# A change to a kernel

A Trainium2 kernel in raw Bass. Each change is traced through the code before it is run; then its result is given, and at the end why.

## The inputs

From the reference program:

~~~python
D_MODEL = 1024
BATCH = 1
SEQ = 256
DEPTH = 2
MEM_TOKENS = 256
GRID_W = 64
A_HEADS = 4
A_HEAD_DIM = D_MODEL // 8
A_WIDTH = A_HEADS * A_HEAD_DIM
A_CONV = 5
A_CHUNK = 128
B_HEADS = 8
B_HEAD_DIM = D_MODEL // 16
B_WIDTH = B_HEADS * B_HEAD_DIM
NA_ROWS = 8
NA_COLS = 16
C_HEADS = 8
C_HEAD_DIM = D_MODEL // 16
C_WIDTH = C_HEADS * 2 * C_HEAD_DIM
Q_BLOCK = 128
X_HEADS = 4
X_HEAD_DIM = D_MODEL // X_HEADS
FFN_HIDDEN = -(-8 * D_MODEL // (3 * 256)) * 256
ROPE_THETA = 10000.0
LN_EPS = 1e-5
DEEPNORM_ALPHA = (2 * DEPTH) ** 0.25
DEEPNORM_BETA = (8 * DEPTH) ** -0.25
N_EVEN = (DEPTH + 1) // 2
N_ODD = DEPTH // 2
EVEN_IN = 4 * A_WIDTH + 4 * A_HEADS + 3 * B_WIDTH
STATE_NEG = -1e30
CTX_LEN = 256
HEAD_DIM = 64
GROUP_W = D_MODEL // 4
N_HEADS = GROUP_W // HEAD_DIM
N_KV_HEADS = N_HEADS // 2
GQ = N_HEADS // N_KV_HEADS
KV_W = N_KV_HEADS * HEAD_DIM
IN_W = 5 * GROUP_W + 2 * (GROUP_W + 2 * KV_W)
SHORT_CONV = 3
CONF_CONV = 31
WINDOW = 128
N_EXPERTS = 16
EPS = 1e-6
def setup_inputs(seed=0):
    out = dict(first_inputs(seed))
    for name, value in second_inputs(seed + 1).items():
        if name != "x":
            out[name + "_2"] = value
    return out
def setup_inputs(seed=0):
    import zlib
    import numpy as np
    out = dict(_drawn_inputs(seed))
    spreads = {}
    factors = {'even_rpb': 8.0,
     'odd_lambda': 7.376,
     'odd_subln_g': 7.491,
     'ada_b_2': 3.68,
     'norm1_g_2': 8.0,
     'norm2_g_2': 45.183,
     'conv_b_b_2': 64.0,
     'conv_ln_g_2': 200.0,
     'conv_ln_b_2': 200.0,
     'sink_2': 8.0,
     'q_norm_g_2': 189.024,
     'k_norm_g_2': 64.0,
     'final_g_2': 200.0,
     'conv_b_w_2': 3.478}
    for name, (base, spread) in spreads.items():
        noise = np.random.default_rng([zlib.crc32(name.encode()), seed]).standard_normal(out[name].shape)
        drawn = base * np.exp(spread * noise) if base else spread * noise
        out[name] = __import__('jax').numpy.asarray(drawn.astype(out[name].dtype))
    for name, factor in factors.items():
        out[name] = (out[name] * factor).astype(out[name].dtype)
    return out
~~~

## The kernel

This version passes the check below. Parts that the changes do not touch are left out, as marked.

~~~python
import math
from contextlib import ExitStack
import numpy as np
import concourse.bass as bass
from concourse import mybir
F32 = mybir.dt.float32
F32R = mybir.dt.float32r
ALU = mybir.AluOpType
ACT = mybir.ActivationFunctionType
AX = mybir.AxisListType
P = 128
D = 1024
KC = D // P
SEQ = 256
T2 = SEQ // P
DEPTH = 2
A_HEADS, A_CONV = 4, 5
A_W = 512
B_HEADS, B_W = 8, 512
# ... lines 20 to 41 left out
COLS = {}
# ... lines 43 to 48 left out
CONSTS = {}
# ... lines 50 to 55 left out
NCONST = _at
EVENTS = ("const_in", "ident_in", "cols_in", "gate_b_in", "gate_w_in", "sink_in", "x_in", "mem_in", "ctx_in", "nab_in", "ln_row_in", "final_row_in", "xT", "proj",
          "var", "rstd", "x_ready", "x2", "conv", "silu", "gate_abs", "gate_exp", "gate_ln1", "gate_ln",
# ... lines 59 to 65 stand in the diff
        m = mat.rearrange("(c p) n -> p c n", p=P)
        for h in range(0, kc, UK):
            units.append((key + (h // UK,), m[:, h:min(h + UK, kc), n0:n1]))
    def matrix(key, mat, kc=KC):
# ... lines 70 to 81 left out
    for layer in range(DEPTH):
# ... lines 83 to 97 left out
    for layer in range(DEPTH):
# ... lines 99 to 117 left out
    def mark(self, kind, key, n=1):
        self.count[kind] = self.count.get(kind, 0) + n
        assert (kind, key) not in self.seen, (kind, key)
# ... lines 121 to 123 left out
def build(nc, w, out, table, stop=None):
# ... lines 125 to 130 left out
    for key, _ in units:
        unit_at[key] = n
        n += 1 if key[0] != "experts" else len(moe_units(key[1])) * (NE // experts_per_group(key[1]))
    with ExitStack() as ctx:
# ... lines 135 to 149 left out
        xT, xT_r = both("xT", [P, KC, 2 * SEQ])
# ... lines 151 to 157 left out
        aff = sb("aff", [P, T2, 2, 32])
# ... lines 159 to 162 left out
        def con(name):
            at, n = CONSTS[name]
            return const[:, at:at + n]
        def col(name, i=0, n=1):
            return cols[:, COLS[name][0] + i:COLS[name][0] + i + n]
        def area(at, *shape, of=arena):
            n = int(np.prod(shape))
            v = of[:, at:at + n]
            if len(shape) == 1:
                return v
            names = "abcd"[:len(shape)]
            return v.rearrange(f"p ({' '.join(names)}) -> p {' '.join(names)}", **dict(zip(names, shape)))
        ident = con("ident")
# ... lines 176 to 210 left out
        y_lo = area(6144, 4, 2 * SEQ)
        y_hi = xT[:, 4:8, :]
        qk = area(8192, 8, 2 * SEQ)
        xhat = area(8192, 4, D)
        v2 = area(12288, 4, 2, P)
# ... lines 216 to 221 stand in the diff
        btmp = area(2048, 2, 512)
        scT = con("mlmask")[:, 0:256].rearrange("p (c s) -> p c s", c=KC)
        mods_rows = [con("mlmask")[:, 256:768], con("sel4")]
        mods_all = con("mlmask")[:, 768:960].rearrange("p (l k s) -> p l k s", l=DEPTH, k=48)
        diag = area(2048, KC, P)
# ... lines 227 to 231 left out
        moe_x, moe_tmp = area(0, KC, P), area(1024, KC, P)
        moe_h, moe_hT = area(2048, D), area(3072, KC, P)
        moe_y, moe_g = area(6144, D), area(7168, 4 * P)
        moe_pick, moe_pick_g = area(7680, 4, P), area(12288, 4, P)
# ... lines 236 to 242 stand in the diff
        S = {k: sem(k) for k in EVENTS}
        MOE = ("pick", "xg_full", "xt", "g_full", "g_sb", "blocks", "halves", "silu", "hid", "ht_full", "ht_sb", "y_sb",
               "sum_full", "sum_free", "one", "one2", "loads")
        M = [{k: sem(f"moe{layer}_{k}") for k in MOE} for layer in range(DEPTH)]
# ... lines 247 to 253 left out
        pool_step = sem("pool_step")
        def signal(kind, key, n=1):
            marks.mark(kind, key, n)
            return S[kind], n
        def after(kind, key):
            return S[kind], marks.value(kind, key)
# ... lines 260 to 270 left out
        def full(key):
            b, n = fills[key]
            return bank_full[b], n
        def freed(key):
            return bank_free[fills[key][0]], 1
        def bank_of(key):
            return bank[fills[key][0]]
        block = ctx.enter_context(nc.Block())
        def unit(stage, i, q, k, scale, v, y, keys=256, bias=None, sink_at=None, size=512, parts=None):
# ... lines 280 to 282 left out
        na_units = [unit("na", h, [half(b_qkT, h // 2, h % 2)], [[half(b_qkT, 4 + h // 2, h % 2)]], 64 ** -0.5,
                         [b_v[:, kb, 64 * h:64 * h + 64] for kb in range(2)],
                         [(y1T[64 * (h % 2):64 * (h % 2) + 64, 4 + h // 2, :], 64 * (h % 2))],
                         bias=nab[:, :, h, :], parts=[tuple(v[64 * (h % 2):64 * (h % 2) + 64, 4 + h // 2] for v in (x_hi, y1_lo))]) for h in range(B_HEADS)]
# ... lines 287 to 315 left out
        QK_AT = dict(cq0=0, cq1=1, ck0=2, ck1=3, dq0=4, dq1=5, dk0=6, dk1=7)
# ... lines 317 to 322 left out
        def _(pe):
# ... lines 324 to 390 left out
            def project_rows2(key, src, tiles):
                wb = w_block(key)
                for t in tiles:
                    b = dense_bank(key + ("out", t))
                    for c in range(KC):
                        mm = pe.matmul(b[:, :], src(c, t), wb(c), start=(c == 0), stop=(c == KC - 1))
                    mm.then_inc(*filled_now(key + ("out", t)))
                read(key, 2)
# ... lines 399 to 411 left out
            def scores(u):
                parts = 1 if u["keys"] == 256 else 2
                for part in range(parts):
                    b = open_bank(("s",) + u["key"] + (part,), 4 + u["n"] % 2 if parts == 1 else (4, 2)[u["n"] % 2] + part)
                    for t in (range(2) if parts == 1 else [part]):
                        for kb in range(len(u["k"])):
                            at = 256 * (t if parts == 1 else kb)
# ... lines 419 to 464 left out
            for kind in range(2):
                g = dense_bank(("gates", kind))
                for d in range(2):
                    for c in range(KC):
                        at = slice(8 * kind + 4 * d, 8 * kind + 4 * d + 4)
# ... lines 470 to 476 left out
            for kind in range(2):
                for d in range(2):
                    for t in range(2):
                        at = 4 * (4 * kind + 2 * d + t)
# ... lines 481 to 538 left out
            for layer in range(DEPTH):
                if layer == 1:
# ... lines 541 to 578 left out
                    pe.wait_ge(*after("y_lo", ("diff", C_HEADS - 1)))
                    out_proj(("odd_out",))
                n0 = 3 * layer
                if layer == 0:
                    pe.wait_ge(*after("xT", ("mem", T2 - 1, 1)))
# ... lines 584 to 588 left out
                pe.wait_ge(*after("xT", (n0, T2 - 1, 1)))
# ... lines 590 to 600 left out
                pe.wait_ge(*after("xT", (n0 + 1, T2 - 1, 1)))
# ... lines 602 to 616 left out
            for layer in range(DEPTH):
                seqs = 2 if layer == 0 else 1
                n_tok = SEQ * seqs
                tiles = range(2 * seqs)
                def gate_rows_of(kind):
                    for s in range(seqs):
                        pe.wait_ge(*after("diag", (layer, kind, s)))
                        for h in range(2):
                            b = dense_bank(("gbc", layer, kind, s, h))
                            pe.matmul(b[:, :], con("ones"), diag[:, 4 * h:4 * h + 4, :].rearrange("p a b -> p (a b)"),
                                      start=True, stop=True).then_inc(*filled_now(("gbc", layer, kind, s, h)))
                def hidden_T(kind, ts, use=None):
# ... lines 629 to 635 left out
                        if use and c >= 3:
                            use(c - 3)
                    if use:
# ... lines 639 to 645 stand in the diff
                    b = dense_bank(("c", layer, name))
                    for c in range(KC):
                        mm = pe.matmul(b[:, 0:n_tok], wb(c)[:, at:at + P], xT[:, c, 0:n_tok], start=(c == 0), stop=(c == KC - 1))
# ... lines 649 to 664 left out
                def square_sums2(names):
                    for name in names:
# ... lines 667 to 670 left out
                        pe.matmul(b[:, 0:n], con("blk64"), sq[:, i, 0:n], start=True, stop=True).then_inc(*filled_now(("qss", layer, name)))
                def rotations(names):
                    for name in names:
                        pe.wait_ge(*(after("proj", ("qk", layer, name)) if name[0] == "c" else after("rms", ("qk", layer, name))))
                        b = open_bank(("rot2", layer, name), 6 + int(name[2]))
                        pe.matmul(b[:, 0:SEQ], con("rot16"), qk[:, QK_AT[name], 0:SEQ], start=True, stop=True)\
                          .then_inc(*filled_now(("rot2", layer, name)))
                for blk, n0, n1 in IN2_BLOCKS:
                    wb = w_block(("in2", layer, blk))
                    if blk in "dc":
                        for i in range(2):
                            chunk(f"{blk}q{i}", wb, P * i)
                        if blk == "c":
                            square_sums2(("dq0", "dq1"))
                        keys(blk + "k", wb, 2 * P)
# ... lines 686 to 699 stand in the diff
                    b = dense_bank(("u", layer, tp))
                    for t in range(2):
                        for c in range(2):
# ... lines 703 to 705 left out
                pe.wait_ge(*after("u_norm", (layer, seqs - 1)))
                for c in range(2):
                    b = dense_bank(("ub", layer, c))
# ... lines 709 to 723 stand in the diff
                    for t in tiles:
                        mm = pe.matmul(logits[:, NE * t:NE * t + NE], xT[:, c, P * t:P * t + P], router[:, layer, c, :],
                                       start=(c == t == 0), stop=(c == KC - 1 and t == tiles[-1]))
                    return mm
                hidden_T(1, tiles, router_chunk)
                pe.wait_ge(*after("aff", layer))
                R = 32 * (seqs - 1) + NE
                b = dense_bank(("affT", layer))
# ... lines 732 to 737 stand in the diff
                    mm = pe.transpose(b[:, 64 * t:64 * t + R], picked[0:R, P * t:P * t + P], ident[0:R, 0:R])
                mm.then_inc(*filled_now(("posT", layer)))
                m, G, order = M[layer], experts_per_group(layer), moe_units(layer)
# ... lines 741 to 746 left out
                with pe.Fori(0, NE // G) as i:
# ... lines 748 to 774 left out
                    for nb in range(2):
                        pe.wait_ge(m["hid"], 2 * i + 1 + nb)
                        product(2 * nb, bank[2 * nb], moe_x)
                        product(2 * nb + 1, bank[2 * nb + 1], moe_x)
                    for nb in range(2):
                        pe.wait_ge(m["hid"], 2 * i + 3 + nb)
# ... lines 781 to 796 left out
        def _(sp):
# ... lines 798 to 811 left out
            for key, view in units:
# ... lines 813 to 816 left out
                if key[0] == "experts":
# ... lines 818 to 820 left out
                    def load(k, expert):
                        name, nb, h, j = order[k % U]
# ... lines 823 to 825 left out
                    def slot_free(k, i):
                        bi, h = (k - RING) // (2 * G), (k - RING) // G % 2
                        sp.wait_ge(m["blocks" if h else "halves"], i * 6 + bi + 1)
                        sp.sem_inc(m["loads"], 1)
# ... lines 830 to 853 left out
            for t in range(T2):
                sp.wait_ge(*after("x_ready", (5 if stop else "final", t)))
            sp.dma_start(out[0].rearrange("(t p) d -> p t d", p=P), x[:, 0:2, :]).then_inc(*signal("out_dma", 0, 16))
            sp.wait_ge(*after("out_dma", 0))
        @block.gpsimd
        def _(pool):
# ... lines 860 to 862 left out
            pool.dma_start(router[:, :, :, :].rearrange("p l c e -> p (l c) e"), w["router_w_2"].rearrange("l (c p) e -> p (l c) e", p=P))\
                .then_inc(*signal("router_in", 0, 16))
            def norm_rows_in(i):
                if i == 0:
                    pool.wait_ge(*after("oT", ("na", B_HEADS - 1)))
                else:
                    for t in range(T2):
                        pool.wait_ge(*after("x_ready", (i - 1, t)))
# ... lines 871 to 875 left out
            at = {place_of("even_out", 0, 0): 0, place_of("mem_q", 0, 0, 0): 1, place_of("gate", 0, 0, 0): 2,
# ... lines 877 to 891 left out
            if stop:
                return
# ... lines 894 to 899 stand in the diff
        @block.scalar
        def _(act):
            steps = [0]
            def link(ins):
                steps[0] += 1
                ins.then_inc(act_step, 1)
                act.wait_ge(act_step, steps[0])
            def copy_T(key, dst, func=ACT.Copy):
                act.wait_ge(*full(key))
                n = dst.shape[1]
                act.activation(dst, bank_of(key)[:, :].rearrange("p (a b) -> p a b", a=n), func)\
                   .then_inc(*freed(key))
            split, hold = [0], [len(split_units)]
            def split_through(n):
                while split[0] < min(n + 1, hold[0]):
# ... lines 915 to 921 left out
                    act.activation(hi_of(u)[:, 0:kc, 0:n_col], ring[:, slot, 0:kc, 0:n_col], ACT.Copy).then_inc(*signal("w_hi", u))
# ... lines 923 to 930 left out
            def evac(key, dst, func=ACT.Copy, a=None):
# ... lines 932 to 940 left out
                act.sem_inc(*freed(key))
                if projected and key == last_out[block_key]:
                    follow(block_key)
            def done(kind, key):
                act.sem_inc(*signal(kind, key))
            def to_T(key, event, dst, t):
                for h in range(2):
                    act.wait_ge(*full(key + (h,)))
                    act.activation(dst[:, 4 * h:4 * h + 4, t * P:t * P + P], bank_of(key + (h,))[:, :].rearrange("p (a b) -> p a b", a=4),
                                   ACT.Copy).then_inc(*signal("xT_hi", event + (h,)))
            def roots(i, *blocks):
                for n, block_key in enumerate(blocks):
                    follow(block_key, last=n < len(blocks) - 1)
                for t in range(T2):
                    act.wait_ge(*after("var", (i, t)))
                    act.activation(std[:, t:t + 1], mv[:, t, 1:2], ACT.Sqrt).then_inc(*signal("rstd", (i, t)))
                if i == 0:
                    act.wait_ge(*after("zero", "scT"))
# ... lines 959 to 965 left out
            def exps(u, scale_in=True):
# ... lines 967 to 971 left out
                for t in range(2):
                    if u["bias"] is None:
# ... lines 974 to 976 left out
                        scale = u["scale"]
                    else:
                        src, scale = pr[:, t, :], 1.0
# ... lines 980 to 1052 left out
            for layer in range(DEPTH):
                if layer == 1:
# ... lines 1055 to 1076 left out
                    def diff_exps(u):
                        act.wait_ge(*after("nmax", u["key"]))
                        for m in range(2):
                            for t in range(2):
                                key = ("s",) + u["key"] + (m,)
                                link(act.activation(diff_probs(u, m)[:, t, :], bank_of(key)[:, 256 * t:256 * t + 256], ACT.Exp,
                                                    bias=small[:, u["n"] % 2, 2 * m + t:2 * m + t + 1], scale=u["scale"],
# ... lines 1084 to 1104 left out
                    for h in range(C_HEADS):
                        act.wait_ge(*after("oT", ("diff", h)))
                        act.activation(x_hi[:, h], y1T[:, h, :], ACT.Copy).then_inc(*signal("y_hi", ("diff", h)))
# ... lines 1108 to 1136 left out
                for k in range(FC // 2):
# ... lines 1138 to 1144 left out
                    act.sem_inc(*freed(key))
                    done("silu", (layer, k))
                    if key == last_out[key[:-2]]:
                        follow(("gate", layer, b))
                        follow(("up", layer, b))
                        for i in range(2 * b, k + 1):
# ... lines 1151 to 1153 left out
                            act.activation(hi, hT[:, c:c + 2, :], ACT.Copy).then_inc(*signal("h_hi", (layer, i)))
# ... lines 1155 to 1164 left out
            if stop:
                return
            def squares_of(layer, kind, ts):
# ... lines 1168 to 1175 stand in the diff
                        act.wait_ge(*after("x2", (0 if layer == 1 else DEPTH - 1, 1, t)))
                    ins = act.activation(xhat[:, t, :], x[:, t, :], ACT.Square, accum_out=mv[:, t, 0:1])
                ins.then_inc(*signal("ssq_act", (layer, kind)))
            for layer in range(DEPTH):
                seqs = 2 if layer == 0 else 1
                n_tok = SEQ * seqs
                tiles = range(2 * seqs)
                def gate_rows_of(kind):
                    for s in range(seqs):
                        for h in range(2):
                            if kind == 1 and s == 0 and h == 0:
                                for t in tiles:
                                    act.wait_ge(*after("x2", (layer, 0, t)))
                            evac(("gbc", layer, kind, s, h), g_row[:, s, 512 * h:512 * h + 512])
                    done("gates_bc", (layer, kind))
                def norm_rows(kind, ts):
                    squares_of(layer, kind, ts)
                    act.wait_ge(*after("ssq2", (layer, kind)))
                    act.activation(std[:, 0:len(ts)], mv[:, 0:len(ts), 1], ACT.Sqrt).then_inc(*signal("rstd", ("n2", layer, kind)))
                def hidden_T(kind, ns):
                    for c in range(KC):
                        act.wait_ge(*full(("h", layer, kind, c)))
                        for s in range(ns):
                            ins = act.activation(xT[:, c, SEQ * s:SEQ * s + SEQ], bank_of(("h", layer, kind, c))[:, SEQ * s:SEQ * s + SEQ],
                                                 ACT.Identity, bias=shift(layer, kind)[:, c, s:s + 1], scale=gain[:, kind, c, s:s + 1])
                        link(ins)
# ... lines 1202 to 1208 stand in the diff
                    evac(("c", layer, f"bv{i}"), sig[:, i, 0:n_tok])
                    done("u_in", (layer, "v", i))
# ... lines 1211 to 1220 stand in the diff
                    done("proj", ("qk", layer, name))
                def squares(names):
                    for name in names:
                        n, i = n_tok if name[1] == "q" else 2 * SEQ, int(name[2])
                        act.wait_ge(*(after("u_in2", (layer, i)) if name[1] == "q" else full(("qss", layer, f"dq{i}"))))
                        act.activation(sq[:, i, 0:n], qk[:, QK_AT[name], 0:n], ACT.Square).then_inc(*signal("sq", (layer, name)))
                def roots(names):
                    for name in names:
                        n, i = n_tok if name[1] == "q" else 2 * SEQ, int(name[2])
                        act.wait_ge(*after("ssq", ("qk", layer, name)))
                        act.activation(qvar[:, i, 0:n], qvar[:, i, 0:n], ACT.Sqrt).then_inc(*signal("rstd", ("qk", layer, name)))
# ... lines 1232 to 1241 left out
                evac(("c", layer, "cv"), v2[:, :, 0, :])
                done("proj", ("v2", layer, "cv"))
                roots(("dk0", "dk1"))
# ... lines 1245 to 1266 stand in the diff
                    act.wait_ge(m["g_full"], i + 1)
                    n = P * len(tiles)
                    act.activation(moe_g[:, 0:n], bank[6][:, 0:n], ACT.Copy).then_inc(m["g_sb"], 1)
                    for nb in range(2):
                        act.wait_ge(m["blocks"], 6 * i + 2 * nb + 1)
                        act.activation(moe_silu[:, nb, :], bank[2 * nb][:, :], ACT.Silu).then_inc(m["silu"], 1)
                    for nb in range(2):
                        act.wait_ge(m["ht_full"], 2 * i + nb + 1)
                        act.activation(moe_hT[:, 4 * nb:4 * nb + 4, :].rearrange("p a b -> p (a b)"), bank[7][:, :], ACT.Copy)\
                           .then_inc(m["ht_sb"], 1)
                    for nb in range(2):
                        act.wait_ge(m["blocks"], 6 * i + 5 + nb)
                        act.activation(moe_y[:, 512 * nb:512 * nb + 512], bank[4 + nb][:, :], ACT.Copy).then_inc(m["y_sb"], 1)
            squares_of("final", 0, range(T2))
            act.wait_ge(*after("ssq2", ("final", 0)))
            act.activation(std[:, 0:2], mv[:, 0:2, 1], ACT.Sqrt).then_inc(*signal("rstd", "final"))
        @block.vector
        def _(dve):
            steps = [0]
            def link(ins):
                steps[0] += 1
                ins.then_inc(dve_step, 1)
                dve.wait_ge(dve_step, steps[0])
            def done(kind, key):
                dve.sem_inc(*signal(kind, key))
            def drop(key):
                dve.sem_inc(*freed(key))
            def ada_T(l, g):
# ... lines 1295 to 1297 left out
                at = COLS["ada_b"][0] + 48 * l + 16 * g
                bias = cols[:, at:at + 16].rearrange("p (j q) -> p j q", j=4).unsqueeze(3).to_broadcast([P, 4, 4, 2])
# ... lines 1300 to 1302 left out
            def residual_norm(i, key):
# ... lines 1304 to 1311 left out
                for t in range(T2):
                    link(dve.bn_aggr(mv[:, t, :], stats[:, t, :, :].rearrange("p a b -> p (a b)")))
                    dve.tensor_scalar(mv[:, t, 1:2], mv[:, t, 1:2], LN_EPS, None, ALU.add).then_inc(*signal("var", (i, t)))
                for t in range(T2):
# ... lines 1316 to 1320 left out
                    dve.tensor_tensor(x[:, t, :], x[:, t, :], ln_row[:, 1, :], ALU.add).then_inc(*signal("x_ready", (i, t)))
            def rest_T(key, event, hi, lo, t):
                for h in range(2):
                    dve.wait_ge(*after("xT_hi", event + (h,)))
                    src = bank_of(key + (h,))[:, :].rearrange("p (a b) -> p a b", a=4)
                    at = (slice(None), slice(4 * h, 4 * h + 4), slice(t * P, t * P + P))
# ... lines 1327 to 1332 left out
            def maxima(u):
# ... lines 1334 to 1337 left out
                for part in range(parts):
                    key = ("s",) + u["key"] + (part,)
                    dve.wait_ge(*full(key))
                    ts = slice(0, 2) if parts == 1 else slice(part, part + 1)
# ... lines 1342 to 1344 left out
                        link(dve.scalar_tensor_tensor(pr[:, ts, 0:n], src[:, :, 0:n], u["scale"], u["bias"][:, ts, :], ALU.mult, ALU.add))
                        if n < u["keys"]:
                            link(dve.tensor_scalar(pr[:, ts, n:], src[:, :, n:], u["scale"], None, ALU.mult))
# ... lines 1348 to 1350 left out
                scale = u["scale"] if u["bias"] is None else 1.0
                if u["sink"] is not None:
                    if scale != 1.0:
                        link(dve.tensor_scalar(small[:, m, 6:8], small[:, m, 6:8], scale, None, ALU.mult))
                        scale = 1.0
# ... lines 1356 to 1497 left out
            for layer in range(DEPTH):
                n0 = 3 * layer
                if layer == 1:
# ... lines 1501 to 1518 left out
                        dve.tensor_tensor(dst, dst, rcos[:, c % 2, :], ALU.add).then_inc(*signal("rope_out", c))
# ... lines 1520 to 1526 left out
                        link(dve.tensor_scalar(small[:, m, 0:4], small[:, m, 12:16], -u["scale"], None, ALU.mult))
# ... lines 1528 to 1558 left out
                    for h in range(C_HEADS):
                        dve.wait_ge(*after("y_hi", ("diff", h)))
                        dve.tensor_tensor(y1_lo[:, h], y1T[:, h, :], x_hi[:, h], ALU.subtract).then_inc(*signal("y_lo", ("diff", h)))
# ... lines 1562 to 1581 left out
                ada_T(layer, 2)
                residual_norm(n0 + 2, ("down", layer))
                if layer == 0:
# ... lines 1585 to 1597 stand in the diff
                        ins = dve.scalar_tensor_tensor(xhat[:, t, :], x[:, t, :], 1.0, x[:, t, :], ALU.mult, ALU.mult,
                                                       accum_out=mv[:, t, 0:1])
                link(ins)
                dve.wait_ge(*after("ssq_act", (layer, kind)))
                dve.tensor_scalar(mv[:, 0:len(ts), 1], mv[:, 0:len(ts), 0], 1.0 / D, EPS, ALU.mult, ALU.add)\
                   .then_inc(*signal("ssq2", (layer, kind)))
# ... lines 1604 to 1610 left out
            dve.wait_ge(*after("x_ready", (5, 1)))
            dve.wait_ge(*after("ctx_in", 0))
            dve.wait_ge(*after("sink_in", 0))
            for layer in range(DEPTH):
                seqs = 2 if layer == 0 else 1
                n_tok = SEQ * seqs
                tiles = range(2 * seqs)
                for kind, name in enumerate(("n1", "n2")):
                    sc = mods_all[:, layer, 24 * kind + 8:24 * kind + 16, :]
                    n = col(name, 8 * layer, 8).unsqueeze(2).to_broadcast([P, KC, 2])
                    ins = dve.scalar_tensor_tensor(gain[:, kind], sc, 1.0, n, ALU.add, ALU.mult)
# ... lines 1622 to 1635 stand in the diff
                    a, b = (v[:, i, 0:n_tok].rearrange("p (s k) -> p s k", k=SEQ) for v in (sig, sq))
                    link(dve.tensor_tensor(u_pad[:, i, 0:seqs, PAD_B:PAD_B + SEQ], a, b, ALU.mult))
                    done("u_in2", (layer, i))
                for i in range(2):
                    y = sig[:, i, 0:n_tok].rearrange("p (s k) -> p s k", k=SEQ)
                    at = 62 * layer + i
                    link(dve.tensor_scalar(y, u_pad[:, i, 0:seqs, 0:SEQ], col("conv_b", at), col("conv_bb", 2 * layer + i), ALU.mult, ALU.add))
# ... lines 1643 to 1649 stand in the diff
                        dve.wait_ge(*full(key))
                        link(dve.tensor_scalar(qvar[:, i, 0:n], bank_of(key)[:, 0:n], 1.0 / HD, EPS, ALU.mult, ALU.add))
                        drop(key)
                        done("ssq", ("qk", layer, name))
                    for i, name in enumerate(names):
                        n = n_tok if name[1] == "q" else 2 * SEQ
                        dve.wait_ge(*after("rstd", ("qk", layer, name)))
                        link(dve.reciprocal(qvar[:, i, 0:n], qvar[:, i, 0:n]))
# ... lines 1658 to 1686 stand in the diff
                    for t in range(2):
                        link(dve.bn_stats(stats[:, 2 * tp + t, 0, :], bank_of(key)[:, 256 * t:256 * t + 256]))
                        link(dve.bn_aggr(mv[:, 2 * tp + t, :], stats[:, 2 * tp + t, 0, :]))
                dve.tensor_scalar(mv[:, 0:len(tiles), 1], mv[:, 0:len(tiles), 1], EPS, None, ALU.add).then_inc(*signal("uvar", layer))
# ... lines 1691 to 1704 left out
                for nb in range(2):
                    for t in tiles:
# ... lines 1707 to 1710 left out
                        xs = x[:, t, 512 * nb:512 * nb + 512]
                        link(dve.tensor_tensor(xs, xs, btmp[:, n % 2, :], ALU.add))
                        n += 1
# ... lines 1714 to 1720 stand in the diff
                dve.wait_ge(*full(key))
                lg = bank_of(key)[:, 0:NE * L].rearrange("p (s t e) -> p s t e", s=seqs, t=T2)
# ... lines 1723 to 1730 left out
                dve.tensor_tensor(aff_of(seqs), aff_of(seqs), total.unsqueeze(3).to_broadcast(wide), ALU.mult)\
                   .then_inc(*signal("aff", layer))
# ... lines 1733 to 1755 left out
                dve.sem_inc(m["hid"], 2)
                dve.sem_inc(m["sum_free"], n_sum)
                with dve.Fori(0, NE // G) as i:
                    for s in range(seqs):
                        ts = slice(2 * s, 2 * s + 2)
# ... lines 1761 to 1770 left out
                    for h in range(2):
                        dve.wait_ge(m["xg_full"], 2 * i + h + 1)
                        for s in range(seqs):
                            shape = [P, 4, G, CAP]
                            src = bank[4 + h][:, :].rearrange("p (c e s k) -> p c e s k", c=4, e=G, s=seqs)[:, :, :, s, :]
                            tmp, dst = (v[:, 4 * h:4 * h + 4, :].rearrange("p c (e s k) -> p c e s k", e=G, s=seqs)[:, :, :, s, :] for v in (moe_tmp, moe_x))
                            a = gain[:, 1, 4 * h:4 * h + 4, s:s + 1].unsqueeze(3).to_broadcast(shape)
                            b = shift(layer, 1)[:, 4 * h:4 * h + 4, s:s + 1].unsqueeze(3).to_broadcast(shape)
                            dve.tensor_tensor(tmp, src, a, ALU.mult).then_inc(m["one2"], 1)
# ... lines 1780 to 1782 left out
                    for nb in range(2):
                        dve.wait_ge(m["silu"], 2 * i + nb + 1)
# ... lines 1785 to 1795 left out
                    dve.tensor_tensor(x[:, t, :], x[:, t, :], a, ALU.add).then_inc(*signal("x2", (layer, 1, t)))
                dve.wait_ge(*after("x2", (layer, 1, tiles[-1])))
# ... lines 1798 to 1801 left out
                dve.tensor_tensor(x[:, t, :], x[:, t, :], g_row[:, 1, :], ALU.mult).then_inc(*signal("x_ready", ("final", t)))
    return marks.seen
def consts():
    c = np.zeros((P, NCONST), np.float32)
    def put(name, v):
        at, n = CONSTS[name]
# ... lines 1808 to 1862 left out
def program(nc, shapes, table, stop=None):
# ... lines 1864 to 1877 left out
~~~

## The check

Each version is built for the chip and then run in the instruction-level simulator with its race detector on. The run must end, and the outputs must be finite and agree with the reference within bounds. A version can fail by a data race, a semaphore race, a deadlock, NaN or inf, wrong values, a read of memory that it has not written, or a refusal by the build. The simulator fills memory that was never written with NaN and refuses most reads of bytes that still belong to an earlier tile.

## Change 1, to the kernel above

~~~diff
--- before.py
+++ after.py
@@ -59,7 +59,7 @@
           "gate_rows", "gate_cols", "decay", "decay_exp", "nmax", "probs", "probs_exp",
           "probsT", "oT", "rope_out", "sq", "rms", "hid", "lam_in", "lam_sums", "lam_exps", "zero", "ssq", "sc_silu",
           "mods_rows", "mods", "diag", "gates_bc", "u_in", "uconv", "u_norm", "yb", "xhat", "hT", "aff_exp", "w_hi", "w_lo", "xT_hi", "y_hi", "y_lo", "h_full", "h_hi", "gate_w_hi",
-          "aff", "top", "out_dma", "ab_in", "logit_max", "router_in", "gbc_free", "u_in2", "uvar", "ssq2", "short", "ssq_act")
+          "aff", "top", "out_dma", "ab_in", "logit_max", "router_in", "u_in2", "uvar", "ssq2", "short", "ssq_act")
 def weight_plan(w):
     units = []
     def block(key, mat, n0, n1, kc=KC):
@@ -216,6 +216,7 @@
         z_pad = area(13312, 2, 2, SEQ + 2)
         u_pad = area(14344, 2, 2, SEQ + 2 * PAD_B)
         u_rows = area(14344, 4, SEQ)
+        yb = area(14344, 2, 2 * SEQ)
         sq = area(0, 2, 2 * SEQ)
         qvar = area(1024, 2, 2 * SEQ)
         rtmp = area(2048, 2, SEQ)
@@ -236,7 +237,7 @@
         moe_silu = area(12800, 2, 512)
         acc = xT[:, :, :].rearrange("p a (b c) -> p (a b) c", c=512)
         def scalar_tiles(layer, kind, ts):
-            return (2, 3) if (layer, kind) == (0, 0) else ts[:len(ts) // 2]
+            return (2, 3, 0) if (layer, kind) == (0, 0) else ts[:len(ts) // 2]
         def shift(layer, k):
             return mods_all[:, layer, 24 * k:24 * k + 8, :]
         LO, HI = 0, 1
@@ -639,7 +640,6 @@
                         for c in range(KC - 3, KC):
                             mm = use(c)
                         mm.then_inc(*filled_now(("logits", layer)))
-                gate_rows_of(0)
                 hidden_T(0, range(4))
                 pe.wait_ge(*after("hT", (layer, 0, KC - 1)))
                 def chunk(name, wb, at):
@@ -686,14 +686,17 @@
                         values2(blk + "v", wb, 3 * P)
                         if blk == "c":
                             square_sums2(("dk0", "dk1"))
+                            rotations(("cq0", "cq1"))
                     else:
                         for name, at in CHUNKS.items():
                             if n0 <= at < n1:
                                 chunk(name, wb, at - n0)
+                        if blk == "b":
+                            gate_rows_of(0)
                         if blk == "ab":
-                            rotations(("dq0", "dq1"))
+                            rotations(("ck0", "ck1", "dq0", "dq1"))
                     read(("in2", layer, blk), 2)
-                rotations(("dk0", "dk1", "cq0", "cq1", "ck0", "ck1"))
+                rotations(("dk0", "dk1"))
                 for c in range(2):
                     pe.wait_ge(*after("uconv", (layer, c)))
                 for tp in range(seqs):
@@ -709,15 +712,15 @@
                     for t in tiles:
                         mm = pe.transpose(b[:, P * t:P * t + P], u_rows[:, t, P * c:P * c + P], ident)
                     mm.then_inc(*filled_now(("ub", layer, c)))
-                pe.wait_ge(*after("rope_out", ("qk", layer, "ck1")))
+                pe.wait_ge(*after("rope_out", ("qk", layer, "dk1")))
                 pe.wait_ge(*after("proj", ("v2", layer, "cv")))
                 us = block2_units(layer)
                 attend(us)
                 pe.wait_ge(*after("oT", us[-1]["key"]))
                 pe.wait_ge(*after("yb", (layer, 1)))
+                pe.wait_ge(*after("short", layer))
                 for nb in range(2):
-                    project_rows2(("out2", layer, nb), lambda c, t: (y_lo[:, c, t * P:t * P + P] if c < 4 else y_hi[:, c - 4, t * P:t * P + P]), tiles)
-                gate_rows_of(1)
+                    project_rows2(("out2", layer, nb), lambda c, t: (y_lo if c < 2 else yb if c < 4 else y_hi)[:, (c, c - 2, c - 4)[(c >= 2) + (c >= 4)], t * P:t * P + P], tiles)
                 logits = open_bank(("logits", layer), 6)
                 def router_chunk(c):
                     pe.wait_ge(*after("hT", (layer, 1, c)))
@@ -732,6 +735,7 @@
                 for t in range(T2):
                     mm = pe.transpose(b[0:R, P * t:P * t + P], aff[:, t].rearrange("p s e -> p (s e)")[:, 0:R], ident)
                 mm.then_inc(*filled_now(("affT", layer)))
+                gate_rows_of(1)
                 pe.wait_ge(*after("top", layer))
                 b = dense_bank(("posT", layer))
                 for t in range(T2):
@@ -894,6 +898,35 @@
             for t in range(T2):
                 pool.wait_ge(*after("x_ready", (4, t)))
             pool.dma_start(x[:, 2:4, :], w["ctx_2"][0].rearrange("(t p) d -> p t d", p=P)).then_inc(*signal("ctx_in", 0, 16))
+            steps = [0]
+            def link(ins):
+                steps[0] += 1
+                ins.then_inc(pool_step, 1)
+                pool.wait_ge(pool_step, steps[0])
+            def gate_diag(layer, kind, seqs):
+                for s in range(seqs):
+                    if s:
+                        pool.wait_ge(*full(("gbc", layer, kind, 0, 1)))
+                    g = mods_all[:, layer, 16 + 24 * kind:24 + 24 * kind, s:s + 1].to_broadcast([P, KC, P])
+                    pool.tensor_tensor(diag, ident.unsqueeze(1).to_broadcast([P, KC, P]), g, ALU.mult)\
+                        .then_inc(*signal("diag", (layer, kind, s)))
+            for layer in range(DEPTH):
+                seqs = 2 if layer == 0 else 1
+                pool.wait_ge(*after("mods", layer))
+                gate_diag(layer, 0, seqs)
+                for i in range(2):
+                    b, c = (y_lo[:, j, 0:SEQ * seqs].rearrange("p (s k) -> p s k", k=SEQ) for j in (i, 2 + i))
+                    z = z_pad[:, i, 0:seqs]
+                    at = 6 * layer + i
+                    pool.wait_ge(*after("ab_in", (layer, 4 + i)))
+                    link(pool.tensor_tensor(z[:, :, 1:1 + SEQ], z[:, :, 1:1 + SEQ], c, ALU.mult))
+                    link(pool.tensor_scalar(c, z[:, :, 0:SEQ], col("conv_a", at), None, ALU.mult))
+                    for j in (1, 2):
+                        link(pool.scalar_tensor_tensor(c, z[:, :, j:j + SEQ], col("conv_a", at + 2 * j), c, ALU.mult, ALU.add))
+                    link(pool.tensor_tensor(b, b, c, ALU.mult))
+                pool.sem_inc(*signal("short", layer))
+                pool.wait_ge(*after("x2", (layer, 0, 2 * seqs - 1)))
+                gate_diag(layer, 1, seqs)
             for t in range(T2):
                 pool.wait_ge(*after("x2", (DEPTH - 1, 1, t)))
             pool.dma_start(g_row[:, 1, :], w["final_g_2"].partition_broadcast(P)).then_inc(*signal("final_row_in", 0, 16))
@@ -1168,8 +1201,10 @@
                 mine = scalar_tiles(layer, kind, ts)
                 if (layer, kind) == (0, 0):
                     act.wait_ge(*after("ctx_in", 0))
-                    act.wait_ge(*after("x_ready", (5, T2 - 1)))
+                    act.wait_ge(*after("var", (5, T2 - 1)))
                 for t in mine:
+                    if (layer, kind, t) == (0, 0, 0):
+                        act.wait_ge(*after("x_ready", (5, 0)))
                     if kind == 1:
                         act.wait_ge(*after("x2", (layer, 0, t)))
                     elif layer:
@@ -1202,7 +1237,6 @@
                         act.sem_inc(*freed(("h", layer, kind, c)))
                         done("hT", (layer, kind, c))
                 norm_rows(0, range(4))
-                gate_rows_of(0)
                 act.wait_ge(*after("mods", layer))
                 hidden_T(0, 2)
                 for i in range(2):
@@ -1211,10 +1245,10 @@
                 for i in range(2):
                     key = ("c", layer, f"bg{i}")
                     act.wait_ge(*full(key))
-                    act.wait_ge(*after("gbc_free", (layer, i)))
                     link(act.activation(sq[:, i, 0:n_tok], bank_of(key)[:, 0:n_tok], ACT.Sigmoid))
                     act.sem_inc(*freed(key))
                     done("u_in", (layer, "g", i))
+                gate_rows_of(0)
                 def qk_evac(name):
                     n = n_tok if name[1] == "q" else 2 * SEQ
                     evac(("c", layer, name), qk[:, QK_AT[name], 0:n])
@@ -1245,22 +1279,29 @@
                 for j, name in enumerate(("ab0", "ab1", "ac0", "ac1")):
                     evac(("c", layer, name), y_lo[:, j, 0:n_tok])
                     done("ab_in", (layer, j))
+                for i in range(2):
+                    key = ("c", layer, f"ah{i}")
+                    act.wait_ge(*full(key))
+                    act.wait_ge(*after("zero", ("z", layer)))
+                    link(act.activation(z_pad[:, i, 0:seqs, 1:1 + SEQ], bank_of(key)[:, 0:n_tok].rearrange("p (s k) -> p s k", k=SEQ), ACT.Copy))
+                    act.sem_inc(*freed(key))
+                    done("ab_in", (layer, 4 + i))
                 act.wait_ge(*after("uvar", layer))
                 act.activation(std[:, 0:len(tiles)], mv[:, 0:len(tiles), 1], ACT.Sqrt).then_inc(*signal("rstd", ("u", layer)))
-                act.wait_ge(*after("short", layer))
+                act.wait_ge(*full(("ub", layer, 1)))
                 for c in range(2):
                     key = ("ub", layer, c)
                     act.wait_ge(*full(key))
                     at = 2 * layer + c
-                    link(act.activation(y_lo[:, 2 + c, 0:n_tok], bank_of(key)[:, 0:n_tok], ACT.Silu, bias=col("cln_b", at), scale=col("cln_g", at)))
+                    link(act.activation(yb[:, c, 0:n_tok], bank_of(key)[:, 0:n_tok], ACT.Silu, bias=col("cln_b", at), scale=col("cln_g", at)))
                     act.sem_inc(*freed(key))
                     done("yb", (layer, c))
                 attend(block2_units(layer))
                 norm_rows(1, tiles)
-                gate_rows_of(1)
                 hidden_T(1, seqs)
                 act.wait_ge(*after("logit_max", layer))
                 act.activation(aff_of(seqs), aff_of(seqs), ACT.Exp).then_inc(*signal("aff_exp", layer))
+                gate_rows_of(1)
                 m, G = M[layer], experts_per_group(layer)
                 act.sem_inc(m["y_sb"], 2)
                 with act.Fori(0, NE // G) as i:
@@ -1585,13 +1626,6 @@
                     norm_T(n0 + 2)
             if stop:
                 return
-            def gate_diag(layer, kind, seqs):
-                for s in range(seqs):
-                    if s:
-                        dve.wait_ge(*full(("gbc", layer, kind, 0, 1)))
-                    g = mods_all[:, layer, 16 + 24 * kind:24 + 24 * kind, s:s + 1].to_broadcast([P, KC, P])
-                    dve.tensor_tensor(diag, ident.unsqueeze(1).to_broadcast([P, KC, P]), g, ALU.mult)\
-                       .then_inc(*signal("diag", (layer, kind, s)))
             def norm_rows(layer, kind, ts):
                 for t in ts:
                     if t not in scalar_tiles(layer, kind, ts):
@@ -1622,14 +1656,11 @@
                 link(ins)
                 done("mods", layer)
                 norm_rows(layer, 0, range(4))
-                gate_diag(layer, 0, seqs)
                 dve.memset(z_pad[:, :, :, 0:1], 0.0)
                 dve.memset(z_pad[:, :, :, SEQ + 1:SEQ + 2], 0.0)
                 dve.memset(u_pad[:, :, :, 0:PAD_B], 0.0)
                 link(dve.memset(u_pad[:, :, :, SEQ + PAD_B:SEQ + 2 * PAD_B], 0.0))
-                dve.wait_ge(*full(("gbc", layer, 0, seqs - 1, 1)))
-                for i in range(2):
-                    done("gbc_free", (layer, i))
+                done("zero", ("z", layer))
                 for i in range(2):
                     dve.wait_ge(*after("u_in", (layer, "v", i)))
                     dve.wait_ge(*after("u_in", (layer, "g", i)))
@@ -1643,7 +1674,18 @@
                     for j in range(1, CONV_B):
                         link(dve.scalar_tensor_tensor(y, u_pad[:, i, 0:seqs, j:j + SEQ], col("conv_b", at + 2 * j), y, ALU.mult, ALU.add))
                     done("uconv", (layer, i))
-                for names in (("dq0", "dq1"), ("dk0", "dk1")):
+                def rotate(names):
+                    for name in names:
+                        v = qk[:, QK_AT[name], 0:SEQ]
+                        key = ("rot2", layer, name)
+                        dve.wait_ge(*full(key))
+                        dve.tensor_tensor(rtmp[:, 0, :], bank_of(key)[:, 0:SEQ], con("sin2"), ALU.mult)
+                        link(dve.tensor_tensor(v, v, con("cos2"), ALU.mult))
+                        drop(key)
+                        link(dve.tensor_tensor(v, v, rtmp[:, 0, :], ALU.add))
+                        done("rope_out", ("qk", layer, name))
+                dve.wait_ge(*full(("gbc", layer, 0, seqs - 1, 1)))
+                for names, others in ((("dq0", "dq1"), ("cq0", "cq1")), (("dk0", "dk1"), ("ck0", "ck1"))):
                     for i, name in enumerate(names):
                         n = n_tok if name[1] == "q" else 2 * SEQ
                         key = ("qss", layer, name)
@@ -1658,29 +1700,8 @@
                         v = qk[:, QK_AT[name], 0:n]
                         link(dve.scalar_tensor_tensor(v, v, col("qn" if name[1] == "q" else "kn", layer), qvar[:, i, 0:n], ALU.mult, ALU.mult))
                         done("rms", ("qk", layer, name))
-                for name in ("dq0", "dq1", "dk0", "dk1", "cq0", "cq1", "ck0", "ck1"):
-                    v = qk[:, QK_AT[name], 0:SEQ]
-                    key = ("rot2", layer, name)
-                    dve.wait_ge(*full(key))
-                    dve.tensor_tensor(rtmp[:, 0, :], bank_of(key)[:, 0:SEQ], con("sin2"), ALU.mult)
-                    link(dve.tensor_tensor(v, v, con("cos2"), ALU.mult))
-                    drop(key)
-                    link(dve.tensor_tensor(v, v, rtmp[:, 0, :], ALU.add))
-                    done("rope_out", ("qk", layer, name))
-                for i in range(2):
-                    key = ("c", layer, f"ah{i}")
-                    dve.wait_ge(*after("ab_in", (layer, 2 + i)))
-                    dve.wait_ge(*full(key))
-                    seq = [v.rearrange("p (s k) -> p s k", k=SEQ) for v in (y_lo[:, 2 + i, 0:n_tok], bank_of(key)[:, 0:n_tok])]
-                    link(dve.tensor_tensor(z_pad[:, i, 0:seqs, 1:1 + SEQ], seq[0], seq[1], ALU.mult))
-                    drop(key)
-                    y = y_lo[:, 2 + i, 0:n_tok].rearrange("p (s k) -> p s k", k=SEQ)
-                    at = 6 * layer + i
-                    link(dve.tensor_scalar(y, z_pad[:, i, 0:seqs, 0:SEQ], col("conv_a", at), None, ALU.mult))
-                    for j in (1, 2):
-                        link(dve.scalar_tensor_tensor(y, z_pad[:, i, 0:seqs, j:j + SEQ], col("conv_a", at + 2 * j), y, ALU.mult, ALU.add))
-                    link(dve.tensor_tensor(y_lo[:, i, 0:n_tok], y_lo[:, i, 0:n_tok], y_lo[:, 2 + i, 0:n_tok], ALU.mult))
-                done("short", layer)
+                    rotate(others)
+                rotate(("dq0", "dq1", "dk0", "dk1"))
                 for tp in range(seqs):
                     key = ("u", layer, tp)
                     dve.wait_ge(*full(key))
@@ -1714,7 +1735,6 @@
                         if nb:
                             done("x2", (layer, 0, t))
                 norm_rows(layer, 1, tiles)
-                gate_diag(layer, 1, seqs)
                 L = len(tiles)
                 wide = [P, seqs, T2, NE]
                 key = ("logits", layer)
~~~

### Trace

1. The hunks in order.
 - `EVENTS`: drops `gbc_free`.
 - Areas: adds `yb = area(14344, 2, 2 * SEQ)`, over `u_rows`.
 - `scalar_tiles`: layer 0, kind 0 becomes `(2, 3, 0)`.
 - PE: `gate_rows_of(0)` moves into block `b`, the rotations are reordered, attention waits on `dk1`, `short` is awaited before `out2`, the `out2` operand picks among three buffers, and `gate_rows_of(1)` moves after `affT`.
 - Pool: gains `link` on `pool_step`, `gate_diag`, and the short convolution on `z_pad` and `y_lo`.
 - Act: new norm waits, moved gate evacuations, `ah` evacuated into `z_pad`, Silu into `yb`.
 - DVE: loses `gate_diag` and the short convolution, signals `zero ("z", layer)`, and interleaves `rotate`.

2. Event counts. `gbc_free` loses its increment `done("gbc_free", (layer, i))` and its wait together. `diag` and `short` each move whole to Pool. `ab_in` gets keys 0 to 5 per layer, all from act, so `ab_in (0,4)` is count 5 and covers `ac1`; layer 1 runs 7 to 12. The counts close.

3. Norm tiles. In layer 0, act now squares 2, 3 and 0, and DVE squares only tile 1, so `ins` still exists for `link(ins)`. Does act read `x[:,0]` too early? `act.wait_ge(*after("x_ready", (5, 0)))` follows the final add on that tile. Act's write of `mv[:,0,0:1]` also follows that event, after the mean was used. Tiles 2 and 3 start after `var (5,1)` and touch `mv[:,2:4]`, `x[:,2:4]` (guarded by `ctx_in`) and `xhat` slots 2 and 3. DVE's `bn_aggr` in `residual_norm` writes only `mv[:,0:2]`. `ssq_act` sits on the last Square, and the Trainium skill's PSUM page states that the ScalarE queue is strict FIFO.

4. Diagonals, kind 0. `diag` is arena 2048 to 3072; `rtmp` is 2048 to 2560 and `btmp` 2048 to 3072. Pool writes after `mods`. In layer 1 that follows DVE's `x2 (0,1,·)`, hence the MoE products and reads of `moe_h`. For s=1, Pool waits on `full(("gbc", layer, kind, 0, 1))`; PE matmuls complete in program order, so both halves have read s=0. DVE waits on `full(("gbc", layer, 0, seqs - 1, 1))` before any `rotate`, so `rtmp` cannot overwrite a live `diag`. The removed `gbc_free` guarded act's write of `sq` (0 to 1024), which does not meet `diag`; older use of `sq` ends before `full(bg)`, through `hT` and `ssq2`.

5. Diagonals, kind 1. Pool waits on `x2 (layer, 0, 2*seqs-1)`, the last tile of nb=1, so `btmp` is finished. PE consumes `diag` after `affT` and before the MoE loop. DVE writes `moe_h` only after `blocks` products, which follow on PE. Could DVE's top-k scratch between `aff` and `top` overlap 2048 to 3072? Those lines and some area definitions are left out, so that overlap is not decided.

6. Does the MoE loop overwrite a gate bank that act still reads? Act evacuates `gbc` kind 1 and only then runs `act.sem_inc(m["y_sb"], 2)`. PE's bank waits at the loop entry are left out, so a wait on those increments is not shown. The DVE consumer of `gates_bc` is also left out. No printed line puts PE, act and DVE in a cycle: `aff_exp` precedes act's gate evacuation, and PE's gate matmuls precede its wait on `top`.

7. Rotations. PE order is cq, ck, dq, dk in banks 6 and 7. DVE order is dq norm, cq rotate, dk norm, ck rotate, dq rotate, dk rotate. First trip: PE puts cq0 in bank 6 after `proj`, and DVE drops it. Middle: ck0 needs that drop, and dq0 needs ck0's drop, which follows the dk norm. The dk norm needs `qss dk` (PE issues it before the cq rotations) and act's `roots(("dk0", "dk1"))`, which precedes the `ab` evacuations. Last: dk0 follows dq0's drop. No cycle appears here.

8. One more possible cycle: PE issues `square_sums2(("dk0", "dk1"))` before `rotations(("cq0", "cq1"))`, while DVE rotates cq before dropping `qss dk`. If `qss` used banks 6 and 7 that would stick. Its bank line is left out, so it cannot be counted as a fault.

9. Short convolution. Act writes `z_pad[:, i, 0:seqs, 1:1 + SEQ]` after `zero ("z", layer)`. DVE's border memsets precede the linked memset on the strict-FIFO VectorE queue, and `done` follows that link, so the borders exist. `moe_silu` (12800 to 13824) overlaps `z_pad` (from 13312), but its DVE reads precede the memsets.

10. Pool computes z·c, then z[0:256]·w0 into `c`, two taps, then b·c. Every dependent instruction is linked. This gives the removed DVE arithmetic. All operands are SBUF, so Pool's lack of PSUM access is respected. The two-input forms split by the same 16 partitions per core. Does Pool accept `scalar_tensor_tensor`? The Trainium skill does not list it for Pool, and does not forbid it.

11. Is `pool_step` fresh? The new counter starts at 0. The semaphore is declared in the printed code with no printed use, and part of Pool's body is left out. An earlier increment there would make the waits pass early; none is printed.

12. `yb`. It spans 14344 to 15368, exactly `u_rows`. Act waits on `full(("ub", layer, 1))` before its first Silu, so all transposes of both c have read `u_rows`. In `out2`, c=0 gives `y_lo` 0, c=2 gives `yb` 0, c=3 gives `yb` 1, c=4 gives `y_hi` 0 and c=7 gives `y_hi` 3. PE waits on `yb (layer,1)` and `short`, so both sources are written. The next layer's `u_pad` memset follows `x2`, after these reads.

13. Act's order is bv, bg, gate rows, the qk work, `ab`/`ac`, `ah`, then `yb`. The gate rows need only PE block `b` and Pool, and Pool is not waiting on act there. Attention waits on `rope_out dk1`, the last rotation DVE signals, so it covers all eight.

14. Weighing: no printed line gives a certain fault. The doubts are the unseen `qss` banks, top-k scratch and Pool prefix. The riskiest new access is act's `yb` over `u_rows`, closed by `act.wait_ge(*full(("ub", layer, 1)))`; the `diag`/`rtmp` overlap is closed by DVE's gate wait. The forecast is that the version passes.

Verdict before the run: it passes the check (chance of passing: 73 in 100).

### Result

The version was refused by the build.

~~~text
ValueError: I-9905: Engine Pool is invalid for TensorScalarPtr instruction. Must be DVE. A scalar_tensor_tensor runs only on the Vector engine (DVE), and the compiler refuses the program. Use nc.vector.scalar_tensor_tensor
  line 1893, in kernel: table = program(bacc.Bacc("TRN2", target_bir_lowering=False, num_devices=1), shapes, None, stop)
  line 1886, in program: return build(nc, w, out, table, stop)
  line 862, in build: @block.gpsimd
  line 925, in _: link(pool.scalar_tensor_tensor(c, z[:, :, j:j + SEQ], col("conv_a", at + 2 * j), c, ALU.mult, ALU.add))
~~~

## Trying a fix

The message says that a `scalar_tensor_tensor` runs only on DVE; line 925, in the Pool block, issues one for taps 1 and 2 of the short convolution. Change 1 moved that line from DVE. Step 10 asked whether Pool accepts the form and left it open. Lines before it, the `tensor_scalar` included, were traced without complaint. A repair keeps the convolution on Pool: each tap becomes a `tensor_scalar` product and a `tensor_tensor` add. The product needs up to 512 elements of scratch, since `b`, `c` and `z` are all live. `xT[:, i]` with i below 2 is below `y_hi`, and is next written after `out2`. The last `in2` matmuls must have read it, which `full(("rot2", layer, "dk1"))` shows. No other printed Pool line uses the form.

~~~diff
--- before.py
+++ after.py
@@ -915,4 +915,5 @@
                 pool.wait_ge(*after("mods", layer))
                 gate_diag(layer, 0, seqs)
+                pool.wait_ge(*full(("rot2", layer, "dk1")))
                 for i in range(2):
                     b, c = (y_lo[:, j, 0:SEQ * seqs].rearrange("p (s k) -> p s k", k=SEQ) for j in (i, 2 + i))
@@ -923,5 +924,7 @@
                     link(pool.tensor_scalar(c, z[:, :, 0:SEQ], col("conv_a", at), None, ALU.mult))
                     for j in (1, 2):
-                        link(pool.scalar_tensor_tensor(c, z[:, :, j:j + SEQ], col("conv_a", at + 2 * j), c, ALU.mult, ALU.add))
+                        tap = xT[:, i, 0:SEQ * seqs].rearrange("p (s k) -> p s k", k=SEQ)
+                        link(pool.tensor_scalar(tap, z[:, :, j:j + SEQ], col("conv_a", at + 2 * j), None, ALU.mult))
+                        link(pool.tensor_tensor(c, c, tap, ALU.add))
                     link(pool.tensor_tensor(b, b, c, ALU.mult))
                 pool.sem_inc(*signal("short", layer))
~~~

Pool now issues only forms that the build accepted before line 925. The wait puts the scratch writes after every `in2` matmul, and PE's wait on `short` puts them before `out2` and so before the next writes of `xT[:, 0:2]`. The rotation of `dk1` needs nothing from this convolution, so the wait closes no cycle. The remaining risks are a left-out alias of `xT[:, 0:2]` and the faults that the refusal may have hidden: the unseen banks and the Pool prefix. Chance of passing: 66 in 100.

The patched version passed the check.

The run confirms that the split taps build on Pool and that the counts close in simulation; the patched version was not run on a chip. The patch cures the fault and keeps the convolution on Pool. Its wait stands before the whole convolution, though only the first write of `tap` needs it, so the two products before that write cannot start until PE's rotation matmul for `dk1` is done. That no left-out line uses `xT[:, 0:2]` meanwhile was assumed; the wait was not tested alone.

## Why change 1 failed

The rule comes from the build's message: the fused `scalar_tensor_tensor` belongs to the Vector engine alone. In the passing kernel the same taps were `dve.scalar_tensor_tensor` on `y_lo` and `z_pad`, so the choice of engine itself protected them. The refusal is raised while the Pool block is traced, before any simulation.

On a chip. The build refuses this version, so no program exists and nothing reaches a chip.

The trace in hindsight. Step 10 went wrong. It asked "Does Pool accept `scalar_tensor_tensor`?", found no ban and went on as if that were permission. Step 14 then left the doubt out of its list and called `yb` the riskiest access. Its statement that "no printed line gives a certain fault" is false: the diff prints the `pool.scalar_tensor_tensor` line that the build refuses.

The printed code gave a warning, though not the rule: every other printed `scalar_tensor_tensor` is a `dve` call, and the diff adds the first Pool one. The Trainium skill's page "VectorE: DVE Perf Modes" names `scalar_tensor_tensor` among the instructions whose SBUF inputs' start partitions the compiler back end compares. That is a hint about the engine and not a ban on Pool.

Step 10's remark that the operands are all SBUF is right but does not settle whether the opcode is legal.

To carry over. When a change moves instructions from DVE to Pool, check each opcode separately for legality on Pool: SBUF operands are not enough, and the fused `scalar_tensor_tensor` is accepted only on DVE. Keep it there, or split it on Pool into forms that the build accepts, here `tensor_scalar` followed by `tensor_tensor`, with a scratch buffer that is free at that time where the product may not overwrite a live operand.
